# A change to a kernel

A Trainium2 kernel in raw Bass. Each change is traced through the code before it is run; then its result is given, and at the end why.

## The inputs

From the reference program:

~~~python
D_MODEL = 2048
BATCH = 1
SEQ = 256
DEPTH = 2
HEAD_DIM = 128
N_HEADS = 8
N_KV_HEADS = 2
IDX_HEADS = 16
IDX_DIM = 64
MAX_TOPK = 256
Q_BLOCK = 128
CONV_CH = 512
CONV_WIDTH = 31
MEM_LEN = 256
MEM_HEADS = 4
FFN_DIM = 4 * D_MODEL
ROPE_THETA = 500000.0
ROT_FRACTION = 4
N_BRANCH = 3
EPS = 1e-6
ATTN_DIM = N_HEADS * HEAD_DIM
KV_DIM = N_KV_HEADS * HEAD_DIM
MEM_DIM = MEM_HEADS * HEAD_DIM
SPLITS = (ATTN_DIM, KV_DIM, KV_DIM, IDX_HEADS * IDX_DIM, IDX_DIM, IDX_HEADS,
          2 * CONV_CH, MEM_DIM, N_BRANCH * D_MODEL)
N_IN = sum(SPLITS)
kernel_name = "hybrid_dsa_conformer_memory_gated_block"
_drawn_inputs = setup_inputs
def setup_inputs(seed: int = 0) -> dict:
    key = jax.random.key(seed)
    ks = jax.random.split(key, 32)
    def nrm(k, shape, fan_in, extra=1.0):
        return jax.random.normal(k, shape, jnp.float32) * (fan_in ** -0.5) * extra
    def gain(k, shape):
        return 1.0 + 0.1 * jax.random.normal(k, shape, jnp.float32)
    def bias(k, shape):
        return 0.02 * jax.random.normal(k, shape, jnp.float32)
    res_scale = (2 * DEPTH) ** -0.5
    x = jax.random.normal(ks[0], (BATCH, SEQ, D_MODEL), jnp.float32)
    mem = jax.random.normal(ks[1], (BATCH, MEM_LEN, D_MODEL), jnp.float32)
    offsets = jax.random.randint(ks[2], (BATCH, 1), 0, 1024, dtype=jnp.int32)
    positions = offsets + jnp.arange(SEQ, dtype=jnp.int32)[None, :]
    return {
        "x": x,
        "mem": mem,
        "positions": positions,
        "norm1_g": gain(ks[3], (DEPTH, D_MODEL)),
        "w_in": nrm(ks[4], (DEPTH, D_MODEL, N_IN), D_MODEL),
        "q_norm_g": gain(ks[5], (DEPTH, HEAD_DIM)),
        "k_norm_g": gain(ks[6], (DEPTH, HEAD_DIM)),
        "mem_norm_g": gain(ks[7], (DEPTH, D_MODEL)),
        "w_mem_kv": nrm(ks[8], (DEPTH, D_MODEL, 2 * MEM_DIM), D_MODEL),
        "mq_norm_g": gain(ks[9], (DEPTH, HEAD_DIM)),
        "mk_norm_g": gain(ks[10], (DEPTH, HEAD_DIM)),
        "conv_in_b": bias(ks[11], (DEPTH, 2 * CONV_CH)),
        "conv_w": nrm(ks[12], (DEPTH, CONV_WIDTH, CONV_CH), CONV_WIDTH),
        "conv_b": bias(ks[13], (DEPTH, CONV_CH)),
        "conv_ln_g": gain(ks[14], (DEPTH, CONV_CH)),
        "conv_ln_b": bias(ks[15], (DEPTH, CONV_CH)),
        "gate_b": bias(ks[16], (DEPTH, N_BRANCH * D_MODEL)),
        "w_attn_o": nrm(ks[17], (DEPTH, ATTN_DIM, D_MODEL), ATTN_DIM),
        "w_mem_o": nrm(ks[18], (DEPTH, MEM_DIM, D_MODEL), MEM_DIM),
        "w_conv_o": nrm(ks[19], (DEPTH, CONV_CH, D_MODEL), CONV_CH),
        "conv_o_b": bias(ks[20], (DEPTH, D_MODEL)),
        "w_out": nrm(ks[21], (DEPTH, D_MODEL, D_MODEL), D_MODEL, res_scale),
        "norm2_g": gain(ks[22], (DEPTH, D_MODEL)),
        "w_up": nrm(ks[23], (DEPTH, D_MODEL, FFN_DIM), D_MODEL),
        "w_down": nrm(ks[24], (DEPTH, FFN_DIM, D_MODEL), FFN_DIM, res_scale),
    }
def setup_inputs(seed=0):
    import zlib
    import numpy as np
    out = dict(_drawn_inputs(seed))
    spreads = {}
    factors = {'q_norm_g': 6.547,
     'k_norm_g': 6.44,
     'mem_norm_g': 8.0,
     'mq_norm_g': 8.0,
     'mk_norm_g': 8.0,
     'conv_in_b': 8.0,
     'conv_b': 5.302,
     'conv_ln_b': 8.0,
     'gate_b': 8.0,
     'conv_o_b': 7.017}
    for name, (base, spread) in spreads.items():
        noise = np.random.default_rng([zlib.crc32(name.encode()), seed]).standard_normal(out[name].shape)
        drawn = base * np.exp(spread * noise) if base else spread * noise
        out[name] = __import__('jax').numpy.asarray(drawn.astype(out[name].dtype))
    for name, factor in factors.items():
        out[name] = (out[name] * factor).astype(out[name].dtype)
    return out
~~~

## The kernel

This version passes the check below. Parts that the changes do not touch are left out, as marked.

~~~python
from contextlib import ExitStack
import numpy as np
import concourse.bass as bass
from concourse import mybir
F32 = mybir.dt.float32
F32R = mybir.dt.float32r
I32 = mybir.dt.int32
ALU = mybir.AluOpType
ACT = mybir.ActivationFunctionType
AX_X = mybir.AxisListType.X
P = 128
LAYERS = 2
SEQ = 256
T = SEQ // P
D = 2048
KT = D // P
# ... lines 17 to 22 left out
FFN = 4 * D
EPS = 1e-6
COL = 512
CB = D // COL
# ... lines 27 to 38 left out
UNITS = 8
CHUNKS = 4
(G_GLUA, G_GLUG, G_IQ0, G_IKW, G_IQ1, G_MK, G_MV, G_MQ, G_KV, G_Q0, G_Q1) = range(FRONT)
PAIR = {g: 1 - i % 2 for i, g in enumerate(
# ... lines 43 to 75 left out
SEEN_KEYS = SEQ + P
# ... lines 77 to 124 left out
X_BLOCK_DONE = [12 + 8 * b for b in range(CB - 1)]
# ... lines 126 to 129 left out
A_LAYER = {"unit": GROUPS * UNITS, "acc0": 35, "acc1": 35, "fill": 116, "tp0": 60, "tp1": 60,
# ... lines 131 to 135 left out
           "glu_here": 1, "glu_tanh": 1, "glu_done": 1, "pad_ready": 1, "conv_tap": TAPS, "conv_added": TAPS - 1,
           "ln_stat": 1,
           "ln_root": 1, "ln_done": 1, "ln_scaled": 1, "y_tanh_ready": 1, "swish_done": 1, "rows_here": 5,
# ... lines 139 to 149 stand in the diff
def paired(l, qu):
    return qu < FFN // D - 1 or l == LAYERS - 1
W_SUMS_AT = [6, 7, 8, 9]
# ... lines 153 to 159 stand in the diff
class Place:
    def __init__(self, names):
        self.n = dict.fromkeys(names, 0)
# ... lines 163 to 167 left out
    def pair_slots(self):
        a, b, c, d = self.ring
        self.ring = [b, d, a, c]
        return [a, b, c, d, b, d, a, c]
# ... lines 172 to 174 left out
    def now(self, name):
        return self.n[name]
    def next(self, name, by=1):
        self.n[name] += by
        self.counted.add(name)
        return self.n[name]
# ... lines 181 to 189 left out
    def emptied(self, name):
        b, k = self.mark[name]
        return b, k + 1
# ... lines 193 to 196 left out
def build(nc, x, mem, positions, norm1_g, w_in, q_norm_g, k_norm_g, mem_norm_g, w_mem_kv, mq_norm_g,
# ... lines 198 to 200 left out
    with ctx:
        kb = 1024
        base = (nc.sbuf_base + 31) // 32 * 32
        ctx.enter_context(nc.sbuf_tensor("arena", [P, nc.sbuf_usable_end - base - 64], mybir.dt.uint8))
        def at(name, shape, offset, dt=F32):
            n = 4
            for s in shape[1:]:
                n *= s
            assert base + offset + n <= nc.sbuf_usable_end, name
            return nc.alloc_sbuf_tensor_at(name, shape, dt, offset=base + int(offset))
# ... lines 211 to 214 left out
        hT_hi, hT_lo = hT[:, 0], hT[:, 1]
        bT_hi = at("bT_hi", [P, KT, SEQ], 96 * kb, F32R)
        bT_lo = at("bT_lo", [P, KT, SEQ], 112 * kb, F32R)
# ... lines 218 to 225 left out
        X = 128 * kb
        x_tok = at("x_tok", [P, T, D], X)
# ... lines 228 to 234 left out
        S = 144 * kb
        W = S + 6 * kb
# ... lines 237 to 246 left out
        merged = at("merged", [P, T, COL], W + 12 * kb)
# ... lines 248 to 254 left out
        index = at("index", [P, SEEN_KEYS], S + 28 * kb)
        u_sum = at("u_sum", [P, 4, COL], W)
        hidT_sum_hi = at("hidT_sum_hi", [P, 4, SEVEN, P], W + 8 * kb, F32R)
# ... lines 258 to 263 stand in the diff
        w_sum_lo = at("w_sum_lo", [P, 4, SEVEN, COL], S + 30 * kb, F32R)
        w_sum_hi = at("w_sum_hi", [P, 4, SEVEN, COL], S + 46 * kb, F32R)
        glu_a = at("glu_a", [P, T, CONV], S + 30 * kb)
# ... lines 267 to 321 left out
        acc = ctx.enter_context(nc.psum_tensor("acc", [P, 2, T, COL], F32))
# ... lines 323 to 328 left out
        def sem(name):
            return ctx.enter_context(nc.semaphore(name))
# ... lines 331 to 339 left out
        sc_free = [sem(f"sc_free{i}") for i in range(2)]
# ... lines 341 to 350 left out
        gain_in = sem("gain_in")
# ... lines 352 to 356 left out
        x_back = sem("x_back")
# ... lines 358 to 362 left out
        scaled = sem("scaled")
# ... lines 364 to 393 left out
        x_new = sem("x_new")
# ... lines 395 to 398 left out
        tokens_summed = sem("tokens_summed")
        tokens_high = sem("tokens_high")
        tokens_ready = sem("tokens_ready")
# ... lines 402 to 407 stand in the diff
        NAMES = ["unit", "acc0", "acc1", "fill", "tp0", "tp1", "tp_hi", "score", "sc0", "sc1",
                 "dve_step", "act_step", "pool_step",
                 "gain_in", "mem_in0", "mem_in1", "front_in", "ln_in", "bias_in", "parked", "x_back", "squared",
# ... lines 411 to 424 left out
        v_out = w_out.rearrange("l (c k p) n -> l c p k n", **chunked)
# ... lines 426 to 439 left out
        def rows(row, parts=P):
# ... lines 441 to 454 left out
        def _(sp):
# ... lines 456 to 461 left out
            def load_pair(pair, source, c0):
                units = here.now("unit")
                slots = here.pair_slots()
                for k, (b, c) in enumerate(PAIR_CHUNKS):
                    here.next("unit", 2)
                    if k < 4:
                        sp.wait_ge(lo_ready, here.now("unit"))
                    elif k < 6:
                        sp.wait_ge(lo_ready, units + (12, 16)[k - 4])
                    else:
                        sp.wait_ge(w_summed, 4 * pair + 4)
                    sp.sem_inc(waited, 1)
                    sp.dma_start(raw[:, slots[k]], source[c, :, :, bass.ds(c0 + b * COL, COL)]).then_inc(landed[slots[k]], 16)
            for l in range(LAYERS):
                for q, (g, c) in enumerate(FRONT_CHUNKS):
                    view, c0, w = FRONT_SRC[g]
                    if l == 0 and q < CB:
                        cols = slice(q * COL, (q + 1) * COL)
# ... lines 480 to 485 left out
                        sp.dma_start(gain[:, cols], rows(norm1_g[0, cols])).then_inc(first_gain[q], 16)
                        sp.dma_start(x_tok[:, :, cols], x_rows[:, :, cols]).then_inc(x_in[q], 16)
# ... lines 488 to 495 left out
                for cb in range(CB):
                    for i in range(3):
                        for c in range(CHUNKS):
                            load(c, v_in[l, c, :, :, bass.ds(GATE0 + i * D + cb * COL, COL)])
                    load(0, v_co[l, 0, :, :, bass.ds(cb * COL, COL)])
# ... lines 501 to 507 stand in the diff
                    for j in range(2):
                        load_pair(pair_number(l, qu, j), v_up[l], qu * D + 2 * j * COL)
# ... lines 510 to 516 left out
            for b in range(CB):
                cols = slice(b * COL, (b + 1) * COL)
                for t in range(T) if b == CB - 1 else (None,):
                    rows_ = slice(0, T) if t is None else slice(t, t + 1)
                    sp.wait_ge(x_new, LAYERS * (CB + CB * FFN // D) - CB + b + 1 + (t or 0))
# ... lines 522 to 525 left out
        def _(pe):
# ... lines 527 to 531 left out
            def unit(u, a_hi, a_lo, kts, w, pair, first, last):
                if first:
                    pe.wait_ge(acc_free[pair], here.next(f"acc{pair}"))
# ... lines 535 to 544 left out
            def fill(name, tiles):
                b = here.fill(name)
                pe.wait_ge(tp_free[b], here.now(f"tp{b}"))
# ... lines 548 to 553 left out
            def emptied(*names):
                for name in names:
                    b, value = here.emptied(name)
                    pe.wait_ge(tp_free[b], value)
            def emptied_before(n):
                for i in range(n):
                    b = (here.bank + i) % 2
                    pe.wait_ge(tp_free[b], here.now(f"tp{b}") + 1)
            def norm_fill(b, t):
# ... lines 563 to 570 stand in the diff
                if first:
                    pe.wait_ge(sc_free[0], here.next("sc0"))
                pe.wait_ge(lo_ready, here.next("unit") + 8)
# ... lines 574 to 581 left out
            def scores(bank, j):
                h = j - MEM_HEADS
                pe.wait_ge(sc_free[bank], here.next(f"sc{bank}"))
                for t in (1, 0):
                    cols = slice(t * P, (t + 1) * P)
# ... lines 587 to 593 left out
            def index_four(q):
                here.fill_both()
                for a in range(2):
                    pe.wait_ge(sc_free[a], here.next(f"sc{a}"))
                    pe.wait_ge(tp_free[a], here.now(f"tp{a}"))
# ... lines 599 to 718 left out
            def merged_fill(t):
                if t == 0:
                    pe.wait_ge(merged_ready, here.next("merged_ready"))
                if t in range(T):
                    fill(("merged", t), [merged[:, t, k * P:(k + 1) * P] for k in range(4)])
# ... lines 724 to 727 left out
            def hidden_fill(i, qu, j):
                if i in HID_FILL:
                    k = HID_FILL.index(i)
                    if k % 2 == 0:
# ... lines 732 to 741 stand in the diff
                    if i == 0:
                        pe.wait_ge(acc_free[1], here.next("acc1"))
                        if pair > 0:
# ... lines 745 to 756 stand in the diff
                    w = [(hi[:, i % 4, dk], lo[:, i % 4, dk]) for dk in range(2)]
                    a = [[(a_hi[:, 2 * u + dk, r], a_lo[:, 2 * u + dk, r]) for r in (rows0, rows1)] for dk in range(2)]
                    if u < SEVEN and b == 0:
                        product(p1, *a[0][0], *w[0], u == 0, u == SEVEN - 1)
# ... lines 761 to 763 left out
                    elif pair == LAST_PAIR and i == 15:
                        product(acc[:, 0, 0], *a[0][0], *w[0], False, False)
                        product(acc[:, 0, 0], *a[1][0], *w[1], False, True).then_inc(rows_summed, 1)
                        product(acc[:, 0, 1], *a[0][1], *w[0], False, False)
                        mm = product(acc[:, 0, 1], *a[1][1], *w[1], False, True)
                    else:
                        for dk in range(2):
                            end = u == UNITS - 1 and dk == 1
                            product(acc[:, 1 - b, 0], *a[dk][0], *w[dk], False, end)
                            mm = product(acc[:, 1 - b, 1], *a[dk][1], *w[dk], u == SEVEN and dk == 0, end and b == 1)
                    mm.then_inc(unit_done, 1)
# ... lines 775 to 786 stand in the diff
                            for x in range(SEVEN):
                                if k < 3:
                                    t_hi, t_lo = s_hi[:, k, x], s_lo[:, k, x]
# ... lines 790 to 801 left out
            def mlp(last, qu, l):
                for j in range(4):
# ... lines 804 to 806 left out
                    for i in range(2 * UNITS):
                        m = 16 * j + i
                        g, u = divmod(m, UNITS)
                        if g == CB:
                            if u == 0:
                                pe.wait_ge(seven_free, pair_number(l, qu, 2))
# ... lines 813 to 824 left out
            for l in range(LAYERS):
# ... lines 826 to 838 left out
                    else:
                        unit(n, *a, (2 * u, 2 * u + 1), COL, PAIR[g], u == 0, u == UNITS - 1)
                    side(n, l)
# ... lines 842 to 854 stand in the diff
        @block.scalar
        def _(act):
            here = Place(NAMES)
            def alone():
                act.sem_inc(waited, 1)
            def split(u, w):
                c = here.ring[u // 2]
                if u % 2 == 0:
                    act.wait_ge(landed[c], here.loaded(c))
                if u == 1 and here.now("unit") == 1:
                    act.wait_ge(first_rest, 16)
                act.wait_ge(unit_done, here.next("unit"))
                act.activation(hi[:, u % 4, :, 0:w], raw[:, c, 2 * (u % 2):2 * (u % 2) + 2, 0:w],
                               ACT.Copy).then_inc(hi_ready, 1)
            def take(name, out_ap, n=4, w=P, scale=1.0):
                act.wait_ge(tp_full, here.next("fill"))
                b = here.fill(name)
                act.activation(out_ap, tp[:, b, 0:n, 0:w], ACT.Copy, scale=scale).then_inc(tp_free[b], 1)
            def take_high(name, out_ap, n=4, scale=1.0, whole=None):
                act.wait_ge(tp_full, here.next("fill"))
                b = here.fill(name)
                if whole is not None:
                    act.activation(whole, tp[:, b, 0:n, :], ACT.Copy, scale=scale).then_inc(tokens_here, 1)
                act.activation(out_ap, tp[:, b, 0:n, :], ACT.Copy, scale=scale).then_inc(tp_hi, 1)
            def square_sum(source, sums):
                if here.now("squared"):
                    act.wait_ge(squared, here.now("squared"))
                here.next("squared")
                act.activation(sc[:, 1].rearrange("p t s -> p (t s)"), source, ACT.Square,
                               accum_out=sums).then_inc(squared, 1)
# ... lines 885 to 891 stand in the diff
                        t = m - n - 2
                        take_norm(b, t, tokens[:, :, t * P:(t + 1) * P] if for_up and b == 0 else None)
            def sums_high(number, dest):
                act.wait_ge(tokens_summed, number)
                act.activation(dest[:, :], s_sum[:, :], ACT.Copy).then_inc(tokens_high, 1)
# ... lines 897 to 929 left out
            def side(n, l):
                for _, what, i, j in [f for f in FILLS[l] if taken_at(f, l) == n]:
                    name = (what, i, j)
                    cols = slice(i * P, (i + 1) * P)
# ... lines 934 to 1084 left out
            def split_of_pair(i, slots):
                b, u = PAIR_UNITS[i]
                c = slots[i // 2]
                if i % 2 == 0:
                    act.wait_ge(landed[c], here.loaded(c))
                act.wait_ge(unit_done, here.next("unit"))
                if b == 1 and u < SEVEN:
# ... lines 1092 to 1098 stand in the diff
                            act.wait_ge(tokens_ready, number)
                        act.wait_ge(w_summed, 4 * pair + k + 1)
                        act.activation(w_sum_hi[:, k], w_sum[:, k], ACT.Copy).then_inc(w_sum_high, 1)
                if i == U_AT[0]:
                    act.activation(u_sum[:, 0], sc_seen[:, 0], ACT.Copy).then_inc(first_copied, 1)
            def hidden_of_pair(i, l, qu, j, with_sums):
                done = 2 * (2 * (l * (FFN // D) + qu) + j)
                for k, n in enumerate(HID_FILL):
                    if i == n + EMPTY_AFTER:
                        kts, cols = slice(8 * j + 4 * (k // 2), 8 * j + 4 * (k // 2) + 4), slice(k % 2 * P, (k % 2 + 1) * P)
                        take_high(("hid", qu, j, k), bT_hi[:, kts, cols],
                                  whole=tokens[:, :, cols] if with_sums and k < 2 else None)
                for b, n in enumerate(HID_SQUARED_AT):
                    if i == n:
                        block = u_sum[:, b::2]
                        act.wait_ge(hid_summed, done + b + 1)
                        act.activation(block, block, ACT.Relu).then_inc(hid_above, 1)
                        act.wait_ge(hid_above, done + b + 1)
                        act.activation(block, block, ACT.Square).then_inc(hid_squared, 1)
            def mlp(first, last, qu, l):
                for m in range(8 * UNITS):
                    j, i = divmod(m, 16)
                    with_sums = j == 1 and paired(l, qu)
                    number = SUMS_BEFORE[l] + 2 + qu if with_sums else 0
                    if j < 2 or paired(l, qu):
                        if i == 0:
                            slots = here.pair_slots()
# ... lines 1126 to 1133 left out
                    if last and m == CB * UNITS + X_BLOCK_DONE[0]:
                        act.wait_ge(seven_free, pair_number(l, qu, 2))
# ... lines 1136 to 1143 left out
            origin = [0]
            for t in range(T):
                take_norm(0, t)
            for l in range(LAYERS):
                origin[0] = here.now("unit")
                for n in range(FRONT * UNITS):
                    split(n % UNITS, width_of(FRONT_UNITS[n][0]))
                    side(n, l)
# ... lines 1152 to 1160 stand in the diff
                here.next("score", MEM_HEADS + HEADS)
                for qu in range(FFN // D):
                    origin[0] = here.now("unit")
                    mlp(qu == 0, qu == FFN // D - 1 and l < LAYERS - 1, qu, l)
                here.layer_done()
        @block.vector
        def _(dve):
            here = Place(NAMES)
            origin, layer_fill = [0], [0]
            def step(ins):
                ins.then_inc(dve_step, 1)
                here.next("dve_step")
            def settle(back=0):
                dve.wait_ge(dve_step, here.now("dve_step") - back)
            def link(ins):
                step(ins)
                settle()
            def alone():
                dve.sem_inc(waited, 1)
            def split(u, w):
                dve.wait_ge(hi_ready, here.next("unit"))
                dve.tensor_tensor(lo[:, u % 4, :, 0:w], raw[:, here.ring[u // 2], 2 * (u % 2):2 * (u % 2) + 2, 0:w],
                                  hi[:, u % 4, :, 0:w].bitcast(F32), ALU.subtract).then_inc(lo_ready, 1)
            def take_low(name, dst, src, n=4, scale=None):
                b = here.fill(name)
                dve.wait_ge(tp_hi, here.next("tp_hi"))
                if scale is None:
                    ins = dve.tensor_tensor(dst, tp[:, b, 0:n, :], src.bitcast(F32), ALU.subtract)
                else:
                    ins = dve.scalar_tensor_tensor(dst, tp[:, b, 0:n, :], scale, src.bitcast(F32), ALU.mult,
                                                   ALU.subtract)
                ins.then_inc(tp_free[b], 1)
            def means(kind, sums):
                dve.wait_ge(squared, here.next("squared", T * CB))
                link(dve.tensor_reduce(mean_sq[:, kind], sums[:, :, :], AX_X, ALU.add))
                dve.tensor_scalar(mean_sq[:, kind], mean_sq[:, kind], 1.0 / D, EPS, ALU.mult,
                                  ALU.add).then_inc(mean_ready, 1)
            def take_norm(b, t):
                here.next("fill")
                kts, cols = slice(4 * b, 4 * b + 4), slice(t * P, (t + 1) * P)
                take_low(("norm", b, t), hT_lo[:, kts, cols], hT_hi[:, kts, cols])
            def scale_block(b):
# ... lines 1203 to 1210 stand in the diff
                        scale_block(b)
                    if m - n - 2 in range(T):
                        take_norm(b, m - n - 2)
            def block_done(e):
                dve.wait_ge(unit_done, origin[0] + e + 5)
            def conv_add(k):
                dve.wait_ge(conv_tap, here.next("conv_tap", 2 if k == 1 else 1))
                if k > 1:
                    dve.wait_ge(conv_added, here.now("conv_added"))
# ... lines 1220 to 1250 left out
            def side(n, l):
                for _, what, i, j in [f for f in FILLS[l] if taken_at(f, l) == n]:
# ... lines 1253 to 1257 left out
                    cols = slice(i * P, (i + 1) * P)
# ... lines 1259 to 1283 left out
                if n in INDEX_ADDED:
# ... lines 1285 to 1289 left out
                    for a in range(2):
                        if j % 2 == 0:
                            here.next(f"sc{a}")
                        for t in range(T):
# ... lines 1294 to 1296 left out
                            else:
                                settle(1)
                                ins = dve.scalar_tensor_tensor(index[:, SEEN[t]], seen, w, index[:, SEEN[t]],
# ... lines 1300 to 1307 left out
                if n == GLU_A_TAKEN:
# ... lines 1309 to 1311 left out
                    for t in range(T):
                        ins = dve.scalar_tensor_tensor(glu_a[:, t], acc[:, PAIR[G_GLUA], t], rstd[:, 0, t:t + 1],
                                                       glu_b[:, 0], ALU.mult, ALU.add)
                    ins.then_inc(acc_free[PAIR[G_GLUA]], 1)
                if n == GLU_G_TAKEN:
                    block_done(LAST[G_GLUG])
                    for t in range(T):
                        ins = dve.scalar_tensor_tensor(glu_g[:, t], acc[:, PAIR[G_GLUG], t], rstd[:, 0, t:t + 1],
# ... lines 1320 to 1386 left out
            def merge(first, c, l):
                for m in range(4 * UNITS):
# ... lines 1389 to 1396 left out
                    if m in GATE_TAKEN:
# ... lines 1398 to 1401 left out
                        for t in range(T):
                            ins = dve.scalar_tensor_tensor(gates[:, i, t], acc[:, (1, 0, 1)[i], t],
# ... lines 1404 to 1407 left out
                    if m == 29:
                        block_done(start + 25)
                        dve.tensor_tensor(merged[:, :, :], acc[:, 0], over(conv_bias[:, :], 1, T),
                                          ALU.add).then_inc(bias_used, 1)
# ... lines 1412 to 1422 left out
            def add_block(b, pair, e, scaled_by=None):
                block_done(e)
                xb = x_tok[:, :, b * COL:(b + 1) * COL]
                if scaled_by is None:
                    dve.tensor_tensor(xb, acc[:, pair], xb, ALU.add).then_inc(x_new, 1)
                else:
                    for t in range(T):
                        ins = dve.scalar_tensor_tensor(xb[:, t], acc[:, pair, t], scaled_by[:, t:t + 1], xb[:, t],
                                                       ALU.mult, ALU.add)
                    ins.then_inc(x_new, 1)
                dve.wait_ge(x_new, here.next("x_new"))
                dve.sem_inc(acc_free[pair], 1)
            def split_of_pair(i, slots):
                b, u = PAIR_UNITS[i]
                c, rows_ = slots[i // 2], slice(2 * (i % 2), 2 * (i % 2) + 2)
                dve.wait_ge(hi_ready, here.next("unit"))
                if b == 1 and u < SEVEN:
                    ins = dve.tensor_tensor(lo[:, i % 4, 1], raw[:, c, 2 * (i % 2) + 1],
                                            hi[:, i % 4, 1].bitcast(F32), ALU.subtract)
# ... lines 1442 to 1449 stand in the diff
                return dve.tensor_tensor(u_sum[:, slot], what, u_sum[:, slot], ALU.add)
            def rest_of_up_pair(i, pair, qu, j, units):
                if i == 0:
                    dve.wait_ge(w_sum_used, pair + 1)
                    dve.wait_ge(seven_free, pair + 1)
# ... lines 1455 to 1459 left out
                if i == 2:
                    dve.wait_ge(unit_done, units + 4)
# ... lines 1462 to 1466 left out
                    dve.sem_inc(hid_summed, 1)
                for k, n in enumerate(HID_FILL):
                    if i == n + EMPTY_AFTER:
# ... lines 1470 to 1496 stand in the diff
                dve.wait_ge(seven_free, LAST_PAIR + 1)
                settle()
                step(add_to_x(0, b0, u_sum[:, 0]))
                step(add_to_x(1, b0, acc[:, 1, 1]))
                step(add_to_x(0, b0 + 1, u_sum[:, 3]))
                step(add_to_x(1, b0 + 1, u_sum[:, 1]))
                settle()
                add_to_x(1, b0, u_sum[:, 2]).then_inc(x_new, 1)
                dve.wait_ge(rows_summed, 1)
# ... lines 1506 to 1512 stand in the diff
                    if i == n:
                        a, b = ((b12, b11), (b22, w_sum[:, 0]), (b22, b12), (b21, w_sum[:, 1]))[k]
                        if k in (1, 3):
                            dve.wait_ge(w_summed, 4 * pair + k)
                        dve.tensor_tensor(w_sum[:, k], a, b, ALU.subtract).then_inc(w_summed, 1)
                for k, n in enumerate(W_SPLIT_AT):
                    if i == n:
                        dve.wait_ge(w_sum_high, 4 * pair + k + 1)
                        dve.tensor_tensor(w_sum_lo[:, k], w_sum[:, k], w_sum_hi[:, k].bitcast(F32), ALU.subtract
                                          ).then_inc(w_sum_ready, 1)
                if i == R11_AT and b0 is not None:
# ... lines 1524 to 1530 stand in the diff
                    link(dve.tensor_tensor(u_sum[:, 1], tp_seen[:, 1], u_sum[:, 0], ALU.add))
                    step(dve.tensor_tensor(u_sum[:, 2], sc_seen[:, 1], u_sum[:, 1], ALU.add))
                if i == U_AT[1]:
                    step(dve.tensor_tensor(u_sum[:, 3], tp_seen[:, 0], u_sum[:, 1], ALU.add))
                    settle()
                    dve.tensor_tensor(u_sum[:, 1], tp_seen[:, 0], u_sum[:, 2], ALU.add).then_inc(seven_free, 1)
            def token_sums(number):
                dve.wait_ge(tokens_here, T * number)
                a11, a12 = tokens[:, 0::2, 0:P], tokens[:, 1::2, 0:P]
                a21, a22 = tokens[:, 0::2, P:SEQ], tokens[:, 1::2, P:SEQ]
                step(dve.tensor_tensor(s_sum[:, 0], a21, a22, ALU.add))
                step(dve.tensor_tensor(s_sum[:, 2], a11, a21, ALU.subtract))
                settle(1)
# ... lines 1544 to 1549 stand in the diff
            def mlp(first, last, l, qu):
                base = here.now("unit")
                for m in range(8 * UNITS):
                    j, i = divmod(m, 16)
                    pair, units = pair_number(l, qu, j), base + 16 * j
                    with_sums = j == 1 and paired(l, qu)
                    if j < 2 or paired(l, qu):
                        if i == 0:
                            slots = here.pair_slots()
# ... lines 1559 to 1615 left out
            for l in range(LAYERS):
# ... lines 1617 to 1628 left out
                merge(True, 0, l)
                alone()
                for c in range(1, CB):
# ... lines 1632 to 1648 stand in the diff
                        sums_low(SUMS_BEFORE[l] + 1, hT_sum_lo, hT_sum_hi)
                for qu in range(FFN // D):
                    origin[0] = here.now("unit")
# ... lines 1652 to 1655 left out
        def _(pool):
            here = Place(NAMES)
            def link(ins):
                ins.then_inc(pool_step, 1)
                pool.wait_ge(pool_step, here.next("pool_step"))
                alone()
# ... lines 1662 to 1679 left out
            def side(n, l):
# ... lines 1681 to 1694 left out
                if n in IQ_TAKEN:
                    i = IQ_TAKEN.index(n)
                    pair = PAIR[(G_IQ0, G_IQ1)[i]]
# ... lines 1698 to 1703 left out
                if n - T in ROWS_TAKEN:
# ... lines 1705 to 1715 left out
                    ins = pool.tensor_tensor(dest, dest, g, ALU.mult)
# ... lines 1717 to 1743 left out
                if n == LN_APPLY:
# ... lines 1745 to 1747 left out
                    pool.tensor_tensor(y_tok[:, :, :], y_tok[:, :, :], over(ln_b[:, :], 1, T),
                                       ALU.add).then_inc(ln_scaled, 1)
# ... lines 1750 to 1769 left out
            for l in range(LAYERS):
                if l == 0:
                    for b in range(CB):
                        pool.wait_ge(x_in[b], 16)
# ... lines 1774 to 1780 stand in the diff
                pool.dma_start(glu_b[:, :, :], rows(v_glu_b[l])).then_inc(front_in, 16)
                for i, g in enumerate((q_norm_g, k_norm_g, mq_norm_g, mk_norm_g)):
                    pool.dma_start(head_gain[:, i], rows(g[l])).then_inc(front_in, 16)
                pool.wait_ge(squared, here.now("squared") + T * CB)
# ... lines 1785 to 1790 left out
                pool.wait_ge(tp_full, here.now("fill") + fills_until(("norm", CB - 1, T - 1), l))
# ... lines 1792 to 1797 left out
                for m in range(4 * UNITS):
                    side(FRONT * UNITS + m, l)
                    if m == BIAS_AT:
                        pool.wait_ge(rows_ready, here.next("rows_ready", len(ROWS)))
                        pool.wait_ge(tp_full, here.now("fill") + fills_until(("conv_out", T - 1, 0), l))
# ... lines 1803 to 1811 left out
                pool.dma_start(x_tok[:, :, :], x_park.rearrange("t p d -> p t d")).then_inc(x_back, 16)
# ... lines 1813 to 1842 left out
~~~

## The check

Each version is built for the chip and then run in the instruction-level simulator with its race detector on. The run must end, and the outputs must be finite and agree with the reference within bounds. A version can fail by a data race, a semaphore race, a deadlock, NaN or inf, wrong values, a read of memory that it has not written, or a refusal by the build. The simulator fills memory that was never written with NaN and refuses most reads of bytes that still belong to an earlier tile.

## Change 1, to the kernel above

~~~diff
--- before.py
+++ after.py
@@ -139,11 +139,11 @@
            "head_mean": 5, "rows_ready": 5, "logits": 12, "exps": 12, "inv_ready": 12, "probs": 12,
            "gate_in": 12, "gate_tanh": 12, "bias_used": CB, "merged_ready": CB, "hid": 4 * (FFN // D)}
 PAIRS_A_QUARTER = 4
-PAIRS_BEFORE = [0, PAIRS_A_QUARTER * (FFN // D) - CB // 2]
-LAST_PAIR = LAYERS * PAIRS_A_QUARTER * (FFN // D) - CB // 2 - 1
+OUT_PAIR = [0, 1 + PAIRS_A_QUARTER * (FFN // D) - CB // 2]
+LAST_PAIR = LAYERS * (1 + PAIRS_A_QUARTER * (FFN // D)) - CB // 2 - 1
 SUMS_BEFORE = [0, FFN // D]
 def pair_number(l, qu, j):
-    return PAIRS_BEFORE[l] + PAIRS_A_QUARTER * qu + j
+    return OUT_PAIR[l] + 1 + PAIRS_A_QUARTER * qu + j
 PAIR_CHUNKS = [(0, 0), (0, 1), (1, 0), (0, 2), (0, 3), (1, 1), (1, 2), (1, 3)]
 PAIR_UNITS = [(b, 2 * c + i) for b, c in PAIR_CHUNKS for i in range(2)]
 SEVEN = 2
@@ -153,7 +153,9 @@
 W_SPLIT_AT = [10, 11, 11, 11]
 W_USED_AT = 11
 R11_AT, U_AT = 13, [14, 15]
-TOKEN_SUMS_AT, NORM_SUMS_AT = 6, 17
+TOKEN_SUMS_AT, NORM_SUMS_AT = 6, 25
+OUT_SUMS_AT = 0
+OUT_BLOCK_DONE = [20, 24, 28]
 HID_FILL = [0, 1, 3, 4]
 HID_SLOT = [0, 2, 3, 1]
 HID_SQUARED_AT = [1, 4]
@@ -258,6 +260,11 @@
         hidT_sum_lo = at("hidT_sum_lo", [P, 4, SEVEN, P], W + 12 * kb, F32R)
         hT_sum_hi = at("hT_sum_hi", [P, 4, SEVEN, P], S + 22 * kb, F32R)
         hT_sum_lo = at("hT_sum_lo", [P, 4, SEVEN, P], S + 26 * kb, F32R)
+        out_sum_hi = at("out_sum_hi", [P, 4, SEVEN, P], 88 * kb, F32R)
+        out_sum_lo = at("out_sum_lo", [P, 4, SEVEN, P], 92 * kb, F32R)
+        out_tokens_sum = at("out_tokens_sum", [P, 4, SEVEN, P], 76 * kb)
+        out_rows = at("out_rows", [P, 4, SEQ], 72 * kb)
+        out_u_sum = at("out_u_sum", [P, 4, COL], 72 * kb)
         tokens = at("tokens", [P, 4, SEQ], S + 54 * kb)
         s_sum = at("s_sum", [P, 4, SEVEN, P], S + 58 * kb)
         w_sum = at("w_sum", [P, 4, SEVEN, COL], S + 30 * kb)
@@ -402,6 +409,9 @@
         first_copied = sem("first_copied")
         seven_free = sem("seven_free")
         tokens_here = sem("tokens_here")
+        out_summed = sem("out_summed")
+        out_high = sem("out_high")
+        out_ready = sem("out_ready")
         hid_summed = sem("hid_summed")
         hid_above = sem("hid_above")
         hid_squared = sem("hid_squared")
@@ -501,7 +511,8 @@
                     load(1, v_mo[l, 0, :, :, bass.ds(cb * COL, COL)])
                     load(2, v_ao[l, 0, :, :, bass.ds(cb * COL, COL)])
                     load(3, v_ao[l, 1, :, :, bass.ds(cb * COL, COL)])
-                for b in range(CB):
+                load_pair(OUT_PAIR[l], v_out[l], 0)
+                for b in range(2, CB):
                     for c in range(CHUNKS):
                         load(c, v_out[l, c, :, :, b * COL:(b + 1) * COL])
                 for qu in range(FFN // D):
@@ -563,8 +574,8 @@
                 if t == 0:
                     pe.wait_ge(scaled, here.next("scaled"))
                 fill(("norm", b, t), [xg[:, b % 2, t, k * P:(k + 1) * P] for k in range(4)])
-            def norm_fills(m):
-                for b, n in enumerate(X_BLOCK_DONE):
+            def norm_fills(m, done=X_BLOCK_DONE):
+                for b, n in enumerate(done):
                     if m - n + 2 in range(T):
                         norm_fill(b, m - n + 2)
             def ikw_unit(s, u, first, last):
@@ -732,10 +743,13 @@
                         pe.wait_ge(hid_squared, here.next("hid"))
                     fill(("hid", qu, j, k), [u_sum[:, HID_SLOT[k], n * P:(n + 1) * P] for n in range(4)])
             def seven_products(l, qu, j):
-                pair = pair_number(l, qu, j)
+                for_out = qu is None
+                pair = OUT_PAIR[l] if for_out else pair_number(l, qu, j)
                 first_of_layer = qu == j == 0
-                a_hi, a_lo = (hT_hi, hT_lo) if j < 2 else (bT_hi, bT_lo)
+                a_hi, a_lo = (hT_hi, hT_lo) if j < 2 and not for_out else (bT_hi, bT_lo)
                 s_hi, s_lo = (hT_sum_hi, hT_sum_lo) if j < 2 else (hidT_sum_hi, hidT_sum_lo)
+                if for_out:
+                    s_hi, s_lo = out_sum_hi, out_sum_lo
                 p1, p5, p6, p7 = sc_seen[:, 0], tp_seen[:, 0], tp_seen[:, 1], sc_seen[:, 1]
                 rows0, rows1 = slice(0, P), slice(P, SEQ)
                 for i, (b, u) in enumerate(PAIR_UNITS):
@@ -745,12 +759,18 @@
                             pe.wait_ge(seven_free, pair)
                         if first_of_layer:
                             emptied_before(2)
+                        if for_out:
                             pe.wait_ge(sc_free[0], here.now("sc0") + 1)
                     if i == PAIR_UNITS.index((1, 0)):
                         pe.wait_ge(acc_free[0], here.next("acc0"))
-                        pe.wait_ge(tokens_ready, SUMS_BEFORE[l] + 1 + (1 + qu if j >= 2 else 0))
+                        if for_out:
+                            pe.wait_ge(out_ready, l + 1)
+                        else:
+                            pe.wait_ge(tokens_ready, SUMS_BEFORE[l] + 1 + (1 + qu if j >= 2 else 0))
                     if first_of_layer and (b, u) == (0, 6):
                         emptied(("norm", CB - 1, 0), ("norm", CB - 1, 1))
+                    if for_out and (b, u) == (0, 6):
+                        emptied(("merged", 1))
                     if j == 2 and b == 0:
                         hidden_here(u, qu)
                     pe.wait_ge(lo_ready, here.next("unit") + 8)
@@ -775,12 +795,15 @@
                     if first_of_layer and i == UP_NORM_FILL:
                         for t in range(T):
                             norm_fill(CB - 1, t)
+                    if for_out:
+                        merged_fill(i - 3)
                     if j in (1, 2):
                         hidden_fill(i, qu, j - 1)
                     if i == W_USED_AT:
                         emptied_before(2)
+                        if for_out:
+                            pe.wait_ge(sc_free[1], here.now("sc1") + 1)
                         if first_of_layer:
-                            pe.wait_ge(sc_free[1], here.now("sc1") + 1)
                             pe.wait_ge(squared, (3 + 2 * l) * T * CB)
                         for k, o in enumerate((p5, p6, p7, acc[:, 1, 1])):
                             pe.wait_ge(w_sum_ready, 4 * pair + k + 1)
@@ -842,13 +865,13 @@
                 merge(True, l)
                 for c in range(1, CB):
                     merge(False, l)
-                for m in range(CB * UNITS):
+                seven_products(l, None, 0)
+                for m in range(2 * UNITS, CB * UNITS):
                     g, u = divmod(m, UNITS)
-                    if m == 6:
-                        emptied(("merged", 1))
+                    if m == 2 * UNITS:
+                        pe.wait_ge(seven_free, OUT_PAIR[l] + 1)
                     unit(u, bT_hi, bT_lo, (2 * u, 2 * u + 1), COL, (1, 0)[g % 2], u == 0, u == UNITS - 1)
-                    merged_fill(m - 3)
-                    norm_fills(m)
+                    norm_fills(m, OUT_BLOCK_DONE)
                 for qu in range(FFN // D):
                     mlp(qu == FFN // D - 1 and l < LAYERS - 1, qu, l)
                 here.layer_done()
@@ -885,7 +908,7 @@
             def take_norm(b, t, whole=None):
                 take_high(("norm", b, t), hT_hi[:, 4 * b:4 * b + 4, t * P:(t + 1) * P], whole=whole)
             def x_side(m, for_up=False):
-                for b, n in enumerate(X_BLOCK_DONE):
+                for b, n in enumerate(OUT_BLOCK_DONE if for_up else X_BLOCK_DONE):
                     if m - n == 1:
                         x_squares(b)
                     if m - n - 2 in range(T):
@@ -1092,7 +1115,7 @@
                     act.activation(hi[:, i % 4, 1], raw[:, c, 2 * (i % 2) + 1], ACT.Copy).then_inc(hi_ready, 1)
                 else:
                     act.activation(hi[:, i % 4], raw[:, c, 2 * (i % 2):2 * (i % 2) + 2], ACT.Copy).then_inc(hi_ready, 1)
-            def side_of_pair(i, pair, number):
+            def side_of_pair(i, pair, number, u_sum=u_sum):
                 for k, n in enumerate(W_SPLIT_AT):
                     if i == n:
                         if k == 2 and number:
@@ -1152,9 +1175,19 @@
                 merge(True, 0, l)
                 for c in range(1, CB):
                     merge(False, c, l)
+                slots = here.pair_slots()
                 for m in range(CB * UNITS):
-                    split(m % UNITS, COL)
+                    if m < 2 * UNITS:
+                        split_of_pair(m, slots)
+                        side_of_pair(m, OUT_PAIR[l], 0, out_u_sum)
+                    else:
+                        split(m % UNITS, COL)
+                    if m == OUT_SUMS_AT + 1:
+                        act.wait_ge(out_summed, l + 1)
+                        act.activation(out_sum_hi[:, :], out_tokens_sum[:, :], ACT.Copy).then_inc(out_high, 1)
                     merged_take(m - 7, slice(KT - 4, KT))
+                    if m == OUT_BLOCK_DONE[0]:
+                        act.wait_ge(seven_free, OUT_PAIR[l] + 1)
                     x_side(m, True)
                     if m == NORM_SUMS_AT + 1:
                         sums_high(SUMS_BEFORE[l] + 1, hT_sum_hi)
@@ -1203,8 +1236,8 @@
                 cols = slice(b * COL, (b + 1) * COL)
                 dve.tensor_tensor(xg[:, b % 2], x_tok[:, :, cols], over(gain[:, cols], 1, T),
                                   ALU.mult).then_inc(scaled, 1)
-            def x_side(m):
-                for b, n in enumerate(X_BLOCK_DONE):
+            def x_side(m, done=X_BLOCK_DONE):
+                for b, n in enumerate(done):
                     if m == n:
                         if b == 0:
                             dve.wait_ge(gain_in, here.next("gain_in", 16))
@@ -1442,8 +1475,10 @@
                 else:
                     ins = dve.tensor_tensor(lo[:, i % 4], raw[:, c, rows_], hi[:, i % 4].bitcast(F32), ALU.subtract)
                 ins.then_inc(lo_ready, 1)
-            def add_to_x(row, b, what):
+            def add_to_x(row, b, what, scaled_=True):
                 cols = slice(b * COL, (b + 1) * COL)
+                if not scaled_:
+                    return dve.tensor_tensor(x_tok[:, row, cols], what, x_tok[:, row, cols], ALU.add)
                 return dve.scalar_tensor_tensor(x_tok[:, row, cols], what, squared_rstd[:, row:row + 1],
                                                 x_tok[:, row, cols], ALU.mult, ALU.add)
             def add_to_u(slot, what):
@@ -1470,27 +1505,27 @@
                         kts, cols = slice(8 * j + 4 * (k // 2), 8 * j + 4 * (k // 2) + 4), slice(k % 2 * P, (k % 2 + 1) * P)
                         here.next("fill")
                         take_low(("hid", qu, j, k), bT_lo[:, kts, cols], bT_hi[:, kts, cols])
-            def rest_of_pair(i, pair, b0, units):
+            def rest_of_pair(i, pair, b0, units, u_sum=u_sum, s_=True):
                 if i == 0:
                     dve.wait_ge(w_sum_used, pair + 1)
-                    step(add_to_x(1, b0, acc[:, 1, 1]))
+                    step(add_to_x(1, b0, acc[:, 1, 1], s_))
                     settle()
                     dve.sem_inc(acc_free[1], 1)
                 if i == 2:
                     dve.wait_ge(unit_done, units + 4)
-                    step(add_to_x(0, b0 + 1, acc[:, 0, 0]))
+                    step(add_to_x(0, b0 + 1, acc[:, 0, 0], s_))
                     dve.wait_ge(seven_free, pair + 1)
-                    step(add_to_x(0, b0, u_sum[:, 0]))
+                    step(add_to_x(0, b0, u_sum[:, 0], s_))
                 if i == 3:
-                    step(add_to_x(1, b0 + 1, acc[:, 0, 1]))
+                    step(add_to_x(1, b0 + 1, acc[:, 0, 1], s_))
                     settle()
                     dve.sem_inc(acc_free[0], 1)
-                    step(add_to_x(0, b0 + 1, u_sum[:, 3]))
-                    add_to_x(1, b0, u_sum[:, 2]).then_inc(x_new, 1)
+                    step(add_to_x(0, b0 + 1, u_sum[:, 3], s_))
+                    add_to_x(1, b0, u_sum[:, 2], s_).then_inc(x_new, 1)
                     here.next("x_new")
                 if i == 9:
                     settle()
-                    add_to_x(1, b0 + 1, u_sum[:, 1]).then_inc(x_new, 1)
+                    add_to_x(1, b0 + 1, u_sum[:, 1], s_).then_inc(x_new, 1)
                     here.next("x_new")
             def last_rest():
                 b0 = CB - 2
@@ -1506,7 +1541,7 @@
                 add_to_x(0, b0 + 1, acc[:, 0, 0]).then_inc(x_new, 1)
                 dve.wait_ge(unit_done, here.now("unit") + 4)
                 add_to_x(1, b0 + 1, acc[:, 0, 1]).then_inc(x_new, 1)
-            def side_of_pair(i, pair, slots, units, b0):
+            def side_of_pair(i, pair, slots, units, b0, u_sum=u_sum, s_=True):
                 b11, b21 = raw[:, slots[0], 0::2], raw[:, slots[0], 1::2]
                 b12, b22 = raw[:, slots[2], 0::2], raw[:, slots[2], 1::2]
                 for k, n in enumerate(W_SUMS_AT):
@@ -1524,7 +1559,7 @@
                     dve.wait_ge(unit_done, units + 5 + PAIR_UNITS.index((0, UNITS - 1)))
                     settle()
                     dve.wait_ge(x_new, here.now("x_new"))
-                    step(add_to_x(0, b0, acc[:, 1, 0]))
+                    step(add_to_x(0, b0, acc[:, 1, 0], s_))
                 if i == U_AT[0]:
                     dve.wait_ge(first_copied, pair + 1)
                     dve.wait_ge(w_sum_used, pair + 1)
@@ -1544,6 +1579,16 @@
                 step(dve.tensor_tensor(s_sum[:, 1], s_sum[:, 0], a11, ALU.subtract))
                 settle()
                 dve.tensor_tensor(s_sum[:, 3], a12, s_sum[:, 1], ALU.subtract).then_inc(tokens_summed, 1)
+            def out_token_sums():
+                link(dve.tensor_tensor(out_rows[:, :], bT_hi[:, 0:4].bitcast(F32), bT_lo[:, 0:4].bitcast(F32), ALU.add))
+                a11, a12 = out_rows[:, 0::2, 0:P], out_rows[:, 1::2, 0:P]
+                a21, a22 = out_rows[:, 0::2, P:SEQ], out_rows[:, 1::2, P:SEQ]
+                step(dve.tensor_tensor(out_tokens_sum[:, 0], a21, a22, ALU.add))
+                step(dve.tensor_tensor(out_tokens_sum[:, 2], a11, a21, ALU.subtract))
+                settle(1)
+                step(dve.tensor_tensor(out_tokens_sum[:, 1], out_tokens_sum[:, 0], a11, ALU.subtract))
+                settle()
+                dve.tensor_tensor(out_tokens_sum[:, 3], a12, out_tokens_sum[:, 1], ALU.subtract).then_inc(out_summed, 1)
             def sums_low(number, low, high):
                 dve.wait_ge(tokens_high, number)
                 dve.tensor_tensor(low[:, :], s_sum[:, :], high[:, :].bitcast(F32), ALU.subtract).then_inc(tokens_ready, 1)
@@ -1632,17 +1677,28 @@
                     origin[0] = here.now("unit")
                     merge(False, c, l)
                 origin[0] = here.now("unit")
+                slots = here.pair_slots()
                 for m in range(CB * UNITS):
-                    split(m % UNITS, COL)
+                    if m < 2 * UNITS:
+                        split_of_pair(m, slots)
+                        if m == R11_AT:
+                            dve.wait_ge(x_back, here.next("x_back", 16))
+                        if m == OUT_SUMS_AT:
+                            out_token_sums()
+                        side_of_pair(m, OUT_PAIR[l], slots, origin[0], 0, out_u_sum, False)
+                    else:
+                        split(m % UNITS, COL)
+                        rest_of_pair(m - 2 * UNITS, OUT_PAIR[l], 0, origin[0] + 2 * UNITS, out_u_sum, False)
+                    if m == OUT_SUMS_AT + 2:
+                        dve.wait_ge(out_high, l + 1)
+                        dve.tensor_tensor(out_sum_lo[:, :], out_tokens_sum[:, :], out_sum_hi[:, :].bitcast(F32),
+                                          ALU.subtract).then_inc(out_ready, 1)
                     merged_low(m - 7, slice(KT - 4, KT))
                     if m == 4:
                         attention_merge(-1)
-                    if m in X_BLOCK_DONE:
-                        b = X_BLOCK_DONE.index(m)
-                        if b == 0:
-                            dve.wait_ge(x_back, here.next("x_back", 16))
-                        add_block(b, (1, 0)[b % 2], 8 * b + 7)
-                    x_side(m)
+                    if m == X_BLOCK_DONE[2]:
+                        add_block(2, 1, 8 * 2 + 7)
+                    x_side(m, OUT_BLOCK_DONE)
                     if m == NORM_SUMS_AT:
                         token_sums(SUMS_BEFORE[l] + 1)
                     if m == NORM_SUMS_AT + 2:
@@ -1774,7 +1830,7 @@
                         alone()
                     pool.dma_start(wide_2[:, :], mem_tokens[1]).then_inc(mem_in[1], 16)
                 else:
-                    pool.wait_ge(seven_free, PAIRS_BEFORE[l])
+                    pool.wait_ge(seven_free, OUT_PAIR[l])
                     alone()
                 pool.dma_start(tap_rows[0:TAPS, :], conv_w[l]).then_inc(front_in, 16)
                 pool.dma_start(tap_rows[TAPS:TAPS + 1, :], conv_b[l].unsqueeze(0)).then_inc(front_in, 16)
~~~

### Trace

1. Hunks in order.
- Numbering: `OUT_PAIR = [0, 15]`, `LAST_PAIR` becomes 31, and `pair_number` shifts by one in layer 0 and by two in layer 1.
- Constants: `NORM_SUMS_AT` goes from 17 to 25; `OUT_SUMS_AT = 0` and `OUT_BLOCK_DONE = [20, 24, 28]` are new.
- Buffers: `out_rows` 72-76 KiB, `out_tokens_sum` 76-80, `out_u_sum` 72-80, `out_sum_hi` 88-92, `out_sum_lo` 92-96.
- Semaphores `out_summed`, `out_high` and `out_ready`.
- SP: output-projection blocks 0 and 1 load by `load_pair`.
- PE: `norm_fills(m, done)`; `seven_products` takes `qu=None`; the output loop starts at m=16 behind `seven_free`.
- ACT: `x_side` uses the new marks; `side_of_pair` takes a `u_sum`; the first 16 output units become pair units.
- DVE: `add_to_x` can go unscaled; `rest_of_pair` and `side_of_pair` take parameters; `out_token_sums` is new; `add_block` stays in this loop for block 2 only.
- Pool: waits `seven_free` against `OUT_PAIR[l]`.

2. Numbering. Layer 0 has pair 0, then 4+4+4+2 = 14 pairs numbered 1 to 14, so the next is 15 = 1+16-2. Layer 1 takes 15, then 16 to 31, and `LAST_PAIR` = 2*17-2-1 = 31. Pool's wait for 15 equals layer 0's total of `seven_free` increments. Consistent.

3. New buffers against `hT`. The line defining `hT` is left out; `bT_hi` at 96 KiB suggests `hT` fills 64-96. Then `out_rows` lies over the high half, k-tiles 8 to 11. Could the gate products still be reading it? DVE at m=0 waits `hi_ready`, which ACT raises after `unit_done` shows the unit four back complete. Gate units are 0 to 23 of the 32 in a merge, so unit 28 being complete covers them. Norm blocks 0 and 1 write only k-tiles 0 to 7 (64-72), clear of `out_u_sum`; block 2 writes 72-76 at m=30, after the last `out_u_sum` read at m=25.

4. Token sums. `link` completes `out_rows`; steps write slots 0 and 2; `settle(1)` covers slot 0 before slot 1 reads it; `settle()` covers slot 1 before slot 3. ACT at m=1 waits `out_summed >= l + 1`, DVE at m=2 waits `out_high`, and PE at i=4 waits `out_ready`. Both written operands exist before PE reads them. The later `out_u_sum` writes over `out_rows` follow the `out_summed` wait on ACT and the `out_high` wait on DVE.

5. PE stalls. Could m=16's `seven_free` wait lock? DVE increments it at m=15, needing `first_copied` (ACT, i=14) and `w_sum_used` (PE, i=11). PE at i=8 waits `emptied(("merged", 1))`, filled at i=4, taken by ACT and DVE at m=8, whose split needs only unit 4 complete. No cycle appears in these lines. ACT's `seven_free` wait at m=20 also protects `tokens`, which lies over `w_sum_hi`, and score bank 1 before `x_squares`.

6. What else occupies 174-206 KiB while `w_sum` is written at m=6 to 9 rests partly on omitted lines. No finding from that.

7. Hand-off from `rest_of_pair` to `x_side`, block 0. The call is `rest_of_pair(m - 2 * UNITS, OUT_PAIR[l], 0, ...)`, so i = m-16. At m=19 (i=3) the last write to row 1, block 0 is `add_to_x(1, b0, u_sum[:, 2], s_).then_inc(x_new, 1)`, followed only by `here.next("x_new")`, which is Python counting and no wait. At m=20 `x_side` meets `OUT_BLOCK_DONE[0]` and calls `scale_block(0)`, a DVE read of `x_tok[:, :, 0:512]`. Is there a wait between?

8. Between them stand m=20's `split`, whose wait is `hi_ready`, and the wait on `gain_in`. `hi_ready` for unit 20 follows ACT's wait on unit 16's completion. Unit 16 needs `acc_free[1]`, released at m=16, and its own split; none of that descends from the m=19 add. `gain_in` is counted 16 at a time, as for a gain load, and no printed line ties it to the add. The removed path did order this: `add_block` ends with `dve.wait_ge(x_new, here.next("x_new"))` before `x_side` reads.

9. Does issue order on DVE suffice? The Trainium skill's Vector engine page says the drain does not make a same-engine read-after-write safe and that a semaphore is what the compiler requires. It also reports that one intervening DVE op removed the stale read in measurement, and the m=20 split is such an op. That observation is about silicon timing, not a declared ordering. The kernel itself waits across intervening ops: `token_sums` issues an independent op and then `settle(1)`, and `side_of_pair` waits `x_new` before another add to `x_tok`. So the read at m=20 is unordered after the write at m=19 on every schedule.

10. Block 1. `scale_block(1)` runs at m=24, where i=8. The final contribution to row 1, block 1 is under `if i == 9`, so m=25: `add_to_x(1, b0 + 1, u_sum[:, 1], s_)`. The scale therefore reads row 1 before one term is added; `xg` lacks that term, which belongs to the output projection. This is program order, so no timing repairs it. PE transposes that `xg` into `hT` k-tiles 4 to 7, and the feed-forward input for those rows is wrong in both layers. The add of `u_sum[:, 3]` to row 0, block 1 at m=19 has no direct `settle()` until m=25 either.

11. Later places. `add_block(2, 1, 8 * 2 + 7)` at m=28 keeps its `x_new` wait before `scale_block(2)`. `x_new` still rises once per block: twice in `rest_of_pair`, then by `add_block`. `token_sums` at m=25 follows ACT's norm takes at m=22 and 23 and waits `tokens_here`. These hold.

12. Weighing. Two faults stand: the unordered read of `x_tok` at m=20, and the scale of an unfinished block 1 at m=24. The first is met earlier and is one the race detector checks; the second puts finite wrong values into `xg` on any schedule. The forecast is a data race on `x_tok` between DVE's last block-0 add and `scale_block(0)`, with wrong values as the alternative if the detector accepts order within the engine.

Verdict before the run: it fails with a data race (chance of passing: 4 in 100).

### Result

The version failed with a data race.

~~~text
RaceCondition: Single-core race (core 0)
READ(x_tok_62) without proper synchronization with prior op WRITE(x_tok_62) which is DVE instruction #525, but this READ is only synchronized with DVE instructions through #523.
Prior Instruction I-21872 : DVE TensorTensor out=[dt.float32@x_tok_62_set+2048:[[4096, 128], [1, 512]]] in=[dt.float32@out_u_sum_98_set+1024:[[2048, 128], [1, 512]], dt.float32@x_tok_62_set+2048:[[4096, 128], [1, 512]]] op=AluOpType.add  update:S[x_new]++1
Current Instruction I-21876 : DVE TensorTensor wait:S[gain_in]>=32 out=[dt.float32@xg_70_set:[[2048, 128], [1, 1024]]] in=[dt.float32@x_tok_62_set:[[4096, 128], [2048, 2], [1, 512]], dt.float32@gain_72_set:[[2048, 128], [0, 2], [1, 512]]] op=AluOpType.mult  update:S[scaled]++1
~~~

## Trying a fix

Steps 7 to 9 found it: #525 is the `u_sum[:, 2]` add to row 1, block 0, and the read ordered only through #523 is `scale_block(0)`. A wait on `x_new` must precede scaling. Step 10's block 1 add must also come first, at i = 8.

~~~diff
--- before.py
+++ after.py
@@ -1524,5 +1524,5 @@
                     add_to_x(1, b0, u_sum[:, 2], s_).then_inc(x_new, 1)
                     here.next("x_new")
-                if i == 9:
+                if i == (9 if s_ else 8):
                     settle()
                     add_to_x(1, b0 + 1, u_sum[:, 1], s_).then_inc(x_new, 1)
@@ -1699,4 +1699,6 @@
                     if m == X_BLOCK_DONE[2]:
                         add_block(2, 1, 8 * 2 + 7)
+                    if m in OUT_BLOCK_DONE:
+                        dve.wait_ge(x_new, here.now("x_new"))
                     x_side(m, OUT_BLOCK_DONE)
                     if m == NORM_SUMS_AT:
~~~

At m = 20 and m = 24 DVE waits for the last add of blocks 0 and 1 before scaling them, and block 1 is then whole. The counts of `x_new` stay as they were, and each wait needs only an earlier DVE instruction, so it adds no cycle. The feed-forward pairs keep i = 9. The remaining risk is a fault hidden after m = 20, likely in left-out lines such as `x_squares`; a pass is the likelier outcome. Chance of passing: 80 in 100.

The patched version passed the check.

The run confirms the patch, though it was not run on a chip. It cures both faults: the `x_new` wait orders the scale, and block 1's last add now comes first at m=24. The wait at m=28 is redundant after `add_block`. DVE gives up only overlap of its last adds with the scale; no part of the change is undone. Neither hunk was run alone, so the need for the move rests on the code.

## Why change 1 failed

The deciding rule lies behind the message, and the Trainium skill's Vector engine page warns of the case: on the Vector engine a read after a write needs a wait or an explicit drain between them. Before the change, `add_block` gave that order by waiting on its own add before `x_side` ran.

The second fault has another rule: on one engine a reader must come after the last contribution in program order, because a wait there cannot cover an add that the same engine has not issued.

Whether the reported pair goes stale on a chip is unclear: the m=20 split stands between, and the page measured one intervening operation as removing the stale read, without promising it. The scale at m=24 would omit a term on any machine; that was not run.

The trace in hindsight. The forecast was right. Steps 7 to 9 decided it. One detail in step 8 is loose: `add_block` does not end with its `x_new` wait, since a `dve.sem_inc(acc_free[pair], 1)` follows it; the order it gives is as stated. Recounted and holding: pairs 0 to 14 then 15 to 31, `LAST_PAIR` 31, (1, 0) at i=4, (0, 6) at i=8, and in the failing version the last block-1 add at m=25.

Step 10's second fault is real in the code. Step 3 rested on the unprinted `hT` line, step 6 on omitted lines, and step 8 partly on the unprinted `gain_in` load. The pass of the patched version shows no checker objection to those placements.

To carry over. When a helper that waited on its own write is replaced by adds spread over later trips, find the last add to each block, check that the reader comes after it in program order, and check that a semaphore wait stands between them even on one engine.
